# A change to a kernel

A Trainium2 kernel in Tile for eight cores. Each change is traced through the code before it is run; then its result is given, and at the end why.

## The inputs

From the reference program:

~~~python
D_MODEL = 1024
BATCH = 1
SEQ = 2048
DEPTH = 1
DEC_BATCH = 1
DEC_SEQ = 512
PAST_LEN = 128
HEAD_DIM = 64
A_HEADS = 8
A_WIDTH = A_HEADS * HEAD_DIM
B_HEADS = 4
B_QK_WIDTH = 2 * B_HEADS * HEAD_DIM
B_WIDTH = B_HEADS * 2 * HEAD_DIM
D_MIX = A_WIDTH + B_WIDTH
IN_SPLITS = (A_WIDTH, A_WIDTH, A_WIDTH, A_WIDTH, B_QK_WIDTH, B_QK_WIDTH, B_WIDTH, B_WIDTH)
D_IN_PROJ = A_WIDTH * 4 + B_QK_WIDTH * 2 + B_WIDTH * 2
DILATED_PATTERNS = ((128, 1), (512, 4), (2048, 16))
BAND_BLOCK = 64
DENSE_Q_BLOCK = 128
ROPE_THETA = 500000.0
ROPE_DIM = HEAD_DIM // 4
NORM_EPS = 1e-6
MASK_VALUE = -1e30
kernel_name = "hybrid_dilated_diff_encoder"
_drawn_inputs = setup_float32
def setup_float32(seed: int = 0) -> dict:
    key = jax.random.key(0)
    ks = jax.random.split(key, 16)
    f32 = jnp.float32
    return {
        "x_prompt": jax.random.normal(ks[0], (BATCH, SEQ, D_MODEL), f32),
        "x_sample": jax.random.normal(ks[1], (DEC_BATCH, DEC_SEQ, D_MODEL), f32),
        "c_prompt": jax.random.normal(ks[2], (BATCH, D_MODEL), f32),
        "c_sample": jax.random.normal(ks[3], (DEC_BATCH, D_MODEL), f32),
        "w_in": jax.random.normal(ks[4], (DEPTH, D_MODEL, D_IN_PROJ), f32) * D_MODEL ** -0.5,
        "w_out": jax.random.normal(ks[5], (DEPTH, D_MIX, D_MODEL), f32) * D_MIX ** -0.5,
        "g_pre": 1.0 + 0.02 * jax.random.normal(ks[6], (DEPTH, D_MODEL), f32),
        "g_post": 1.0 + 0.02 * jax.random.normal(ks[7], (DEPTH, D_MODEL), f32),
        "w_ada": jax.random.normal(ks[8], (DEPTH, D_MODEL, 3 * D_MODEL), f32) * (0.5 * D_MODEL ** -0.5),
        "b_ada": 0.01 * jax.random.normal(ks[9], (DEPTH, 3 * D_MODEL), f32),
        "lam_q1": 0.1 * jax.random.normal(ks[10], (DEPTH, HEAD_DIM), f32),
        "lam_k1": 0.1 * jax.random.normal(ks[11], (DEPTH, HEAD_DIM), f32),
        "lam_q2": 0.1 * jax.random.normal(ks[12], (DEPTH, HEAD_DIM), f32),
        "lam_k2": 0.1 * jax.random.normal(ks[13], (DEPTH, HEAD_DIM), f32),
        "g_sub": 1.0 + 0.02 * jax.random.normal(ks[14], (DEPTH, 2 * HEAD_DIM), f32),
    }
def setup_float32(seed=0):
    import zlib
    import numpy as np
    out = dict(_drawn_inputs(seed))
    spreads = {}
    factors = {'g_pre': 6.734,
     'g_post': 8.0,
     'b_ada': 3.918,
     'lam_q1': 8.0,
     'lam_q2': 3.569,
     'g_sub': 8.0}
    for name, (base, spread) in spreads.items():
        noise = np.random.default_rng([zlib.crc32(name.encode()), seed]).standard_normal(out[name].shape)
        drawn = base * np.exp(spread * noise) if base else spread * noise
        out[name] = __import__('jax').numpy.asarray(drawn.astype(out[name].dtype))
    for name, factor in factors.items():
        out[name] = (out[name] * factor).astype(out[name].dtype)
    return out
def setup_inputs():
    return {k: jnp.asarray(v).astype(jnp.bfloat16) for k, v in setup_float32(0).items()}
~~~

## The kernel

This version passes the check below. Parts that the changes do not touch are left out, as marked.

~~~python
import math
import numpy as np
import concourse.bass as bass
import concourse.tile as tile
from concourse import mybir
F32 = mybir.dt.float32
BF = mybir.dt.bfloat16
HF = mybir.dt.float16
ALU = mybir.AluOpType
ACT = mybir.ActivationFunctionType
AX = mybir.AxisListType
GROUP = [list(range(8))]
D = 1024
# ... lines 14 to 19 left out
SCALE = 0.125
# ... lines 21 to 43 left out
def _masks():
# ... lines 45 to 50 left out
    band = np.abs(c - n) <= 64
    same = (c - n) % 4 == 0
    m[:, 256:384] = np.where(band, 0.0, NEG)
    m[:, 384:512] = np.where(band | same, 0.0, NEG)
    m[:, 512:640] = band.astype(np.float32) + same.astype(np.float32)
    for j in (640, 896):
        m[:, j:j + 128] = np.where(n >= c, 0.0, NEG)
# ... lines 58 to 68 stand in the diff
        t = 0.0
        for d in u.get("deps", ()):
# ... lines 71 to 91 stand in the diff
                self.slots[tag].remove(min(self.slots[tag]))
# ... lines 93 to 109 stand in the diff
def kernel(tc, ins, outs):
    nc = tc.nc
    V, S, G, T, Y = nc.vector, nc.scalar, nc.gpsimd, nc.tensor, nc.sync
    lam_init = 0.8 - 0.6 * math.exp(0.0)
    import contextlib
    with contextlib.ExitStack() as st:
        P1 = st.enter_context(tc.tile_pool(name="const", bufs=1))
        W2 = st.enter_context(tc.tile_pool(name="work", bufs=2))
        PB = st.enter_context(tc.tile_pool(name="psb", bufs=2, space=bass.MemoryType.PSUM))
        PX = st.enter_context(tc.tile_pool(name="psx", bufs=2, space=bass.MemoryType.PSUM))
        PS = st.enter_context(tc.tile_pool(name="pss", bufs=2, space=bass.MemoryType.PSUM))
# ... lines 121 to 123 left out
        DR = st.enter_context(tc.tile_pool(name="dr", bufs=1, space=bass.MemoryType.DRAM))
        st.enter_context(nc.allow_non_contiguous_dma(reason="small strided loads"))
# ... lines 126 to 136 left out
        S.dma_start(crow[0:8, :], ins["c_prompt"][0].rearrange("(k p) -> k p", p=128))
        S.dma_start(crow[8:16, :], ins["c_sample"][0].rearrange("(k p) -> k p", p=128))
        wada = PE_.tile([128, 8, 384], BF, name="wada", tag="wh")
        Y.dma_start(wada[:], ins["w_ada"][0].rearrange("(k p) c -> p k c", p=128))
        xo = PE_.tile([128, 3, D], BF, name="xo", tag="xv")
# ... lines 142 to 180 left out
        def open_block(n, shared):
            nonlocal cc
            cc = block.enter_context(tc.collective(replica_groups=GROUP, sems=n, shared_outs=shared))
            sems[:] = list(cc.sems)
        open_block(6, [modall[:], hb_f, ha_f, vr_f, recv0[:]])
        def send(out_t, in_t, **pattern):
            rs, c = sems.pop(0), cc
# ... lines 188 to 209 left out
        def own_norm(j):
# ... lines 211 to 217 left out
            pt = PX.tile([128, 8, 128], HF, name="pt", tag="ex") if j == 1 else PB.tile([128, 8, 128], HF, name="pt", tag="big")
# ... lines 219 to 272 left out
        got_a = send(ha_f, hTa[:].rearrange("p k t -> p (k t)"), repeat="R p f -> S p R f")
        V.tensor_scalar(gs8[:], gsT[:], 0.5 * (1.0 - lam_init), None, op0=ALU.mult)
        V.tensor_tensor(lt[:], lamv[:, 0::2, :], lamv[:, 1::2, :], op=ALU.mult)
        V.tensor_reduce(l2[:], lt[:], axis=AX.X, op=ALU.add)
        S.activation(l2[:], l2[:], ACT.Exp)
        V.tensor_tensor(nlam[:], l2[:, 1:2], l2[:, 0:1], op=ALU.subtract)
        V.tensor_scalar(nlam[:], nlam[:], -lam_init, None, op0=ALU.add)
# ... lines 280 to 284 left out
        lowQB = P1.tile([128, 2560], HF, name="lowQB")
# ... lines 286 to 295 left out
        G.memset(lowQB[64:128, :], 0.0)
# ... lines 297 to 300 left out
        Y.dma_start(vd[PO + 2048 + 256:SO, :], zer[0:64, 0, :])
        Y.dma_start(vd[SO + 512:PADDED, :], zer[0:64, 0, :])
        vsd = DR.tile([512, 129], BF, name="vsd")
        vBs = P1.tile([128, 4, 129], BF, name="vBs")
        got_b()
        got_a()
        od = Order(big=2, ex=2, sm=2, PT=2, qk=3, pe=6, fin=1)
# ... lines 308 to 313 stand in the diff
                for n in range(2):
                    def emit(j=j, n=n):
                        r = rows[j]
                        ht, off, sq = dst[j]
                        pv = PB.tile([128, 512], F32, name="pv", tag="big")
                        for k in range(8):
                            T.matmul(pv[0:r], ht[:, k, off:off + r], wv[:, k, 512 * n:512 * n + 512],
                                     start=(k == 0), stop=(k == 7))
                        if n == 0:
                            S.copy(vsend[0:r, :, j, 0:64], pv[0:r].rearrange("p (h e) -> p h e", h=8))
                        else:
                            vb = pv[0:r].rearrange("p (h e) -> p h e", h=4)
                            V.tensor_copy(vsend[0:r, 0::2, j, 65:193], vb)
                            S.copy(vsend[0:r, 1::2, j, 65:193], vb)
                    yield unit(emit, [("PE", 2.1), ("A", .5)] if n == 0 else [("PE", 2.1), ("V", .6), ("A", .5)],
                               deps=["hTa" if j == 1 else "hTb", "wv%d" % n], slot="big",
                               sets={"vown": 0.0} if (j, n) == (1, 1) else {})
            def emit():
                send(vr_f, vsend[:].rearrange("p r t f -> p r (t f)"), rearrange="R P S F -> S P R F")()
            yield unit(emit, [("P", .1)], deps=["vown"], sets={"vrecv": 9.0})
        hS = PE_.tile([128, 8, 512], HF, name="hS", tag="wh")
        def th_hs():
            def emit():
                for k in range(0, 8, 2):
                    V.tensor_copy(hS[:, k:k + 2, :].rearrange("p k (r t) -> p k r t", r=8),
                                  hallb[:, :, k:k + 2, 128:192].rearrange("p r k t -> p k r t"))
            yield unit(emit, [("V", 1.4)], deps=["hallb"], sets={"hS": 0.0})
        qks = {}
        def th_mm():
            for g in (4, 0, 1, 2, 3):
                for h in range(2):
                    def emit(g=g, h=h):
                        if h == 0:
                            qks[g] = WE.tile([128, 4, 256], HF, name="qk", bufs=3)
                        pp = PX.tile([128, 2, 256], F32, name="pp", tag="ex")
                        for v in range(2):
                            u = 2 * h + v
                            for k in range(8):
                                hh = hS[:, k, 128 * u:128 * u + 128] if g == 4 else \
                                    (hallb if g < 2 else halla)[:, (4 * g + u) % 8, k, 0:128]
                                T.matmul(pp[:, v, :], hh, wq[:, k, :], start=(k == 0), stop=(k == 7))
                        S.copy(qks[g][:, 2 * h:2 * h + 2, :], pp[:])
                    yield unit(emit, [("PE", 2.1), ("A", .5)], slot="ex", hold=[("qk", "qk%d" % g)] if h == 0 else [],
                               deps=["wq", "hS" if g == 4 else ("hallb" if g < 2 else "halla")],
                               sets={"mm%d" % g: 0.0} if h else {})
        def th_tr():
            for g in (4, 0, 1, 2, 3):
# ... lines 361 to 371 left out
                def trans(a, g=g):
# ... lines 373 to 392 left out
                    cp = V.tensor_copy if a == 0 else S.copy
                    cp(q_lo, src(lo, False))
                    S.copy(k_up, src(up, plain))
                    for o_, i_, p_ in ((q_up, q_lo, False), (k_lo, k_up, plain)):
                        if g < 4 and not p_:
                            for hh in range(2):
                                Y.dma_start(o_[:, hh], i_[:, hh])
                        else:
                            Y.dma_start(o_, i_)
                yield unit(lambda g=g, trans=trans: trans(1), [("PE", .6), ("A", .5), ("A", .5), ("Y", 1.6)], slot="sm",
                           deps=["rope%d" % g], sets={"B%d" % g: 4.5})
                yield unit(lambda g=g, trans=trans: trans(0), [("PE", .6), ("V", .35), ("A", .5), ("Y", 2.4)], slot="sm",
                           deps=["rope%d" % g], drop=["qk%d" % g], sets={"A%d" % g: 4.5, "tr%d" % g: 0.0})
        def th_values():
            def emit():
                for t in range(2):
                    for h in range(2):
                        c = PO + 1024 * t + 512 * h
                        Y.dma_start(vd[c:c + 512, :].rearrange("(r i) d -> i r d", i=64),
                                    vrecv[64 * h:64 * h + 64, :, t, 0:65])
                Y.dma_start(vd[SO:SO + 512, :].rearrange("(r i) d -> i r d", i=64), vrecv[0:64, :, 2, 0:65])
                Y.dma_start(vsd[:, :].rearrange("(r i) d -> i r d", i=64), vrecv[0:64, :, 2, 65:194])
            yield unit(emit, [("Y", 3.5)], deps=["vrecv", "tr3"], sets={"vd": 2.5})
        wg = P1.tile([128, 8, D], BF, name="wg", tag="wgv")
        GT = P1.tile([128, 8, 320], BF, name="GT")
        wo_box = []
        def th_gates():
            def emit():
                S.dma_start(wg[:, :, 0:512], w_r[:, :, 1536:2048])
# ... lines 422 to 438 stand in the diff
                wo_box.append(wo)
                Y.dma_start(wo[:], ins["w_out"][0].rearrange("(k p) c -> p k c", p=128))
            yield unit(emit, [("Y", .6)], deps=["G"], sets={"wo": 9.0})
        def cols(base, start, n, step):
            a = base + start
            return slice(a, a + (n - 1) * step + 1, step)
        def qtiles(seq):
            groups = []
            if seq == 0:
                for b0 in range(0, 16, 4):
                    groups.append(("W", [dict(L=16, b=b, r=0, dil=1, mi=b) for b in range(b0, b0 + 4)]))
                for r in range(4):
                    groups.append(("W", [dict(L=4, b=b, r=r, dil=4, mi=16 + 4 * r + b) for b in range(4)]))
                for r0 in range(0, 16, 4):
                    groups.append(("F", [dict(r=r, dil=16, mi=32 + r) for r in range(r0, r0 + 4)]))
            else:
                groups.append(("W", [dict(L=4, b=b, r=0, dil=1, mi=b) for b in range(4)]))
                groups.append(("H", [dict(r=r, dil=4, mi=4 + r) for r in range(4)]))
            return groups
        QO = (0, 2048)
        KO = (PO, SO)
        def qsel(tl, seq, kind, d):
            b = d.get("b", 0)
            return tl[:, cols(QO[seq], d["r"] + 128 * b * d["dil"], 128, d["dil"])]
        def ksel(tl, seq, kind, d, start, n):
            return tl[:, cols(KO[seq], d["r"] + start * d["dil"], n, d["dil"])]
        mAs = [P1.tile([128, 48], HF, name="mA0"), P1.tile([128, 8], HF, name="mA1")]
        def span(kind, d):
            lo, hi = 0, 256 if kind == "W" else 128
            if kind == "W":
# ... lines 469 to 478 stand in the diff
                half, o = i % 2, (i // 2) * w
# ... lines 480 to 485 stand in the diff
                half, o = i % 2, (i // 2) * w
                jk = W2.tile([128, 256], BF, name="jk")
                V.tensor_tensor_reduce(out=jk[:, lo:hi], in0=pm[:, half, o + lo:o + hi], in1=mask[:, lo:hi],
# ... lines 489 to 497 stand in the diff
            x = {}
            def one():
                x["pr"] = pr = PB.tile([n, 2, 512], F32, name="pr", tag="big")
                for u in range(4):
                    T.matmul(pr[:, 0, 128 * u:128 * u + 128], m[:, u:4 * n:4], nidf[:], start=True, stop=True)
                for r in range(4):
                    T.matmul(pr[:, 1, r::4], m[:, 4 * n + n * r:4 * n + n * r + n], nidf[:], start=True, stop=True)
                if seq == 0:
                    x["p2"] = p2 = PS.tile([n, 512], F32, name="pr2", tag="sm")
                    for i in range(32):
                        T.matmul(p2[:, 16 * i:16 * i + 16], nidf[:, i::32], m[:, 32:48], start=True, stop=True)
                with tc.high_priority():
                    if seq == 0:
                        mm1 = P1.tile([n, 512], F32, name="mm1")
                        V.tensor_copy(mm1[:], pr[:, 0, :])
                        V.tensor_tensor(mm1[:], mm1[:], pr[:, 1, :], op=ALU.min)
# ... lines 514 to 516 left out
                    else:
                        V.tensor_copy(lowQA[64:65, 2048:2560], pr[:, 0, :])
                        V.tensor_tensor(lowQA[64:65, 2048:2560], lowQA[64:65, 2048:2560], pr[:, 1, :], op=ALU.min)
            if seq == 0:
                yield unit(one, [("PE", 1.5), ("V", 1.8), ("Y", .6)], slot="big", hold=[("sm", "mxsm")], drop=["mxsm"],
                           sets={"mrowA0": 2.5})
            else:
                yield unit(one, [("PE", .6), ("V", 1.2)], slot="big", sets={"mrowA1": 0.0})
        ngs = [P1.tile([128, 4], HF, name="ng%d" % a) for a in range(5)]
        mxs = [P1.tile([128, 4, 2], F32, name="mx%d" % a) for a in range(4)]
# ... lines 527 to 589 stand in the diff
        WE3 = st.enter_context(tc.tile_pool(name="pework", bufs=6, reuse_waits="tile"))
        WO = st.enter_context(tc.tile_pool(name="owork", bufs=2, reuse_waits="tile"))
        WL = st.enter_context(tc.tile_pool(name="latework", bufs=2, reuse_waits="tile"))
        vd1 = PL.tile([128, 17, 65], BF, name="vd1")
        vd4 = PL.tile([128, 5, 4, 65], BF, name="vd4")
        vd16 = PL.tile([128, 16, 65], BF, name="vd16")
        vs1 = PL.tile([128, 5, 65], BF, name="vs1")
        vs4 = PL.tile([128, 4, 65], BF, name="vs4")
        gg = PL.tile([128, 2, 1152], F32, name="gg")
        xr = PL.tile([128, 3, D], BF, name="xr")
        def th_late():
            def emit():
                Y.dma_start(vd1[:], vd[PO - 64:PO - 64 + 17 * 128, :].rearrange("(c p) d -> p c d", p=128))
                Y.dma_start(vd4[:].rearrange("p c r d -> p c (r d)"),
                            vd[0:2560, :].rearrange("(c i r) d -> i c (r d)", c=5, r=4))
                Y.dma_start(vd16[:].rearrange("p r d -> p (r d)"), vd[PO:PO + 2048, :].rearrange("(j r) d -> j (r d)", r=16))
                Y.dma_start(vs1[:], vd[SO - 64:SO - 64 + 5 * 128, :].rearrange("(c p) d -> p c d", p=128))
                Y.dma_start(vs4[:].rearrange("p r d -> p (r d)"), vd[SO:SO + 512, :].rearrange("(j r) d -> j (r d)", r=4))
                Y.dma_start(vBs[:], vsd[:, :].rearrange("(c p) d -> p c d", p=128))
            yield unit(emit, [("Y", 3.0)], deps=["vd"], sets={"vlate": 4.0, "vBs": 4.0})
            def emit():
                for i, (r, sq) in enumerate(((slice(0, 128), 0), (slice(0, 64), 0), (slice(64, 128), 1))):
                    n = r.stop - r.start
                    s = min(i, 1)
                    g3 = gd[:, :].rearrange("(r s b) f -> s r (b f)", s=2, b=3)[sq, 5:8, :]
                    Y.dma_start(gg[r, s, :].rearrange("p (r x) -> p r x", r=3), g3.unsqueeze(0).to_broadcast([n, 3, 384]))
                for j, p, c in ((0, 0, 0), (0, 64, 1), (1, 0, 2), (1, 64, 4), (2, 0, 3)):
                    Y.dma_start(xr[p:p + 64, j, :], xrow(c))
            yield unit(emit, [("Y", 5.0)], deps=["mrowA0", "wo"], sets={"ggl": 7.0})
            def emit():
                for s in range(2):
                    G.tensor_tensor(gg[:, s, 128:], gg[:, s, 128:], gpost[:], op=ALU.mult)
            yield unit(emit, [("P", 4.1)], deps=["ggl"], sets={"gg": 0.0})
        send4 = PL.tile([64, 8, 192], HF, name="send4")
        sends = [tl[0:64, 0:1536].rearrange("p (r f) -> p r f", r=8) for tl in (upQA, upKA, upQB, upKB)] + [send4[:]]
        recvs = [recv0[0:64], recv0[64:128], recv1[0:64], recv2[:], recv1[64:128]]
        def scores(blocks, mask):
            pm = PX.tile([128, 512], F32, name="px", tag="ex")
            pe = WE3.tile([128, 512], BF, name="pe")
# ... lines 629 to 636 stand in the diff
                seq = 1 if a == 4 else 0
                q0 = 512 * a
                jobs = []
                pieces = []
                for dil in (1, 4):
                    if seq and dil == 4:
                        break
                    for i in range(4):
                        if i % 2 == 0:
                            bl, jb = [], []
                        b, r = (4 * a + i, 0) if dil == 1 else (a, i)
                        if seq:
                            b, r = i, 0
                        qs = lowQA[:, cols(q0, 128 * i if dil == 1 else i, 128, dil)]
                        for u in range(2):
                            o = 256 * (i % 2) + 128 * u
                            s0 = 128 * b - 64 + 128 * u
                            bl.append((lowKA[:, cols(KO[seq], r + s0 * dil, 128, dil)], qs, o, 128))
                            vt = vs1[:, b + u, :] if seq else (vd1[:, b + u, :] if dil == 1 else vd4[:, b + u, r, :])
                            oc = slice(128 * i, 128 * i + 128) if dil == 1 else slice(i, 512, 4)
                            jb.append((vt, o, 128, oc))
                        if i % 2:
                            pieces.append((bl, mK, jb, False))
                bl, jb = [], []
                for r in range(4 if seq else 16):
                    if seq:
                        bl.append((lowKA[:, cols(KO[1], r, 128, 4)], lowQA[:, cols(q0, r, 128, 4)], 128 * r, 128))
                        jb.append((vs4[:, r, :], 128 * r, 128, slice(r, 512, 4)))
                    else:
                        bl.append((lowKA[:, cols(KO[0], r, 128, 16)], lowQA[:, cols(q0, r, 32, 16)], 32 * r, 32))
                        jb.append((vd16[:, r, :], 32 * r, 32, slice(r, 512, 16)))
                mask = mH.unsqueeze(1).to_broadcast([128, 4, 128]) if seq else \
# ... lines 669 to 701 stand in the diff
                seq = 1 if a == 4 else 0
                c0 = 512 * a
# ... lines 704 to 718 stand in the diff
            for a in order:
                seq = 1 if a == 4 else 0
# ... lines 721 to 738 stand in the diff
        def th_x(order):
            for i, a in enumerate(order):
                def emit(i=i, a=a):
                    if i == 2:
                        block.close()
                        ogs.extend(WO.tile([128, 8, D], BF, name="o%d" % j, tag="o") for j in range(2))
                        open_block(5, [recv1[:], recv2[:], ogs[0][:], ogs[1][:]])
                    send(recvs[a], sends[a], rearrange="R P S F -> S P R F")()
                yield unit(emit, [("P", .3)], deps=["AV%d" % a, "D%d" % a], sets={"recv%d" % a: 5.0})
        GCOL = ((128, 192), (0, 256), (64,))
        def th_fin(j, deps):
# ... lines 750 to 752 left out
            def emit():
                x["y"] = y = WF.tile([128, D], BF, name="y")
                G.tensor_copy(y[0:r, 0:512].rearrange("p (h e) -> p h e", h=8), rv[0:r, :, 0:64])
                x["dd"] = dd = WF.tile([128, 4, 128], F32, name="dd")
                V.scalar_tensor_tensor(dd[0:r], rv[0:r, 1::2, 64:192], nlam[0:r], rv[0:r, 0::2, 64:192],
                                       op0=ALU.mult, op1=ALU.add)
                x["sv"] = sv = W2.tile([128, 4], F32, name="sv")
                junk = W2.tile([128, D], BF, name="junk", tag="junk")
                for h in range(4):
                    S.activation(junk[0:r, 0:128], dd[0:r, h, :], ACT.Square, accum_out=sv[0:r, h:h + 1])
                V.tensor_scalar(sv[0:r], sv[0:r], 1.0 / 128, EPS, op0=ALU.mult, op1=ALU.add)
                G.tensor_tensor(sv[0:r], sv[0:r], mhalf[0:r], op=ALU.pow)
            yield unit(emit, [("V", .7), ("A", 1.3), ("V", .1), ("P", 1.0)], deps=deps, hold=[("fin", "fin%d" % j)], sets={"f%d" % j: 0.0})
            def emit():
                V.tensor_tensor(x["y"][0:r, 512:1024].rearrange("p (h e) -> p h e", h=4), x["dd"][0:r],
                                x["sv"][0:r].unsqueeze(2).to_broadcast([r, 4, 128]), op=ALU.mult)
            yield unit(emit, [("V", .65)], deps=["f%d" % j], sets={"fy%d" % j: 0.0})
            def emit():
                x["yT"] = yT = WF.tile([128, 8, 128], BF, name="yT")
                pt = PS.tile([128, 8, 128], BF, name="pty", tag="sm")
                for k in range(8):
                    T.transpose(pt[:, k, 0:r], x["y"][0:r, 128 * k:128 * k + 128], idb[0:r, 0:r])
                for i, c in enumerate(GCOL[j]):
                    V.tensor_tensor(yT[:, :, 64 * i:64 * i + 64], pt[:, :, 64 * i:64 * i + 64], GT[:, :, c:c + 64], op=ALU.mult)
            yield unit(emit, [("PE", .6), ("V", .7)], slot="sm", deps=["fy%d" % j, "G"], sets={"fT%d" % j: 0.0})
            def emit():
# ... lines 779 to 784 left out
                else:
                    pg = PB.tile([128, 2, 512], F32, name="pgo", tag="big")
                    pgs = [pg[0:r, n, :] for n in range(2)]
                for n in range(2):
# ... lines 789 to 791 left out
                    S.activation(junk[0:r, 512 * n:512 * n + 512], pgs[n], ACT.Square, scale=1.0 / 32, accum_out=ss[0:r, n:n + 1])
                    V.tensor_tensor(tt[0:r, n, :], pgs[n], gg[0:r, min(j, 1), 128 + 512 * n:640 + 512 * n], op=ALU.mult)
                V.tensor_scalar(ss[0:r, 0:1], ss[0:r, 0:1], ss[0:r, 1:2], EPS, op0=ALU.add, op1=ALU.add)
                G.tensor_tensor(ss[0:r, 0:1], ss[0:r, 0:1], mhalf[0:r, 0:1], op=ALU.pow)
                V.scalar_tensor_tensor(ot[0:r], tt[0:r].rearrange("p a b -> p (a b)"), ss[0:r, 0:1], xr[0:r, j, :], op0=ALU.mult, op1=ALU.add)
            yield unit(emit, [("PE", 4.2), ("A", .6), ("V", .9), ("P", .6), ("V", 1.2)], hold=[("big", "pg%d" % j)] if j < 2 else [], drop=["fin%d" % j] + (["pg%d" % j] if j < 2 else []),
                       deps=["fT%d" % j, "wo", "gg"], sets={"fo%d" % j: 0.0})
            def emit():
                o0, ot = outs[0][0], x["ot"]
                if j == 2:
                    block.close()
                    o2 = WO.tile([64, 8, D], BF, name="o2", tag="o")
                    open_block(1, [o2[:]])
                    send(o2[:], ot[0:r], repeat="R p f -> S p R f")()
                    Y.dma_start(o0[1536:2048, :].rearrange("(r i) d -> i r d", r=8), o2[:])
                    return
                o = ogs[j]
                send(o[:], ot[:], repeat="R p f -> S p R f")()
                for h, d in enumerate((0, 512) if j == 0 else (1024, None)):
                    dst_ = outs[1][0] if d is None else o0[d:d + 512, :]
                    Y.dma_start(dst_.rearrange("(r i) d -> i r d", r=8), o[64 * h:64 * h + 64])
            yield unit(emit, [("P", .3), ("Y", 1.0)], deps=["fo%d" % j], sets={"out%d" % j: 15.0})
        order = (0, 1, 4, 2, 3)
        od.add(th_late())
        od.add(th_exp(order), 0.1)
        od.add(th_av(order), 0.2)
        od.add(th_dil(order), 0.0)
        od.add(th_x(order))
        od.add(th_fin(0, ["recv0", "recv1"]), 0.0)
# ... lines 821 to 823 stand in the diff
~~~

## The check

Each version is built for the chip and then run in the instruction-level simulator with its race detector on. The run must end, and the outputs must be finite and agree with the reference within bounds. A version can fail by a data race, a semaphore race, a deadlock, NaN or inf, wrong values, a read of memory that it has not written, or a refusal by the build. The simulator fills memory that was never written with NaN and refuses most reads of bytes that still belong to an earlier tile. Tile gives a tile its slot at its first write; tiles of one tag take their slots in the order in which the code first writes them, while other ready work may be reordered; a deadlock over slots is found when the kernel is built.

## Change 1, to the kernel above

~~~diff
--- before.py
+++ after.py
@@ -58,11 +58,12 @@
         m[:, j + 128:j + 256] = np.where(n <= c, 0.0, NEG)
     return m.astype(ml_dtypes.bfloat16)
 class Order:
+    GAP = 0.12
     def __init__(self, **slots):
         self.free = dict.fromkeys(("PE", "A", "V", "P", "Y"), 0.0)
         self.ev, self.held = {}, {}
         self.slots = {k: [0.0] * n for k, n in slots.items()}
-        self.threads = []
+        self.threads, self.pending = [], []
     def add(self, gen, pen=0.0):
         self.threads.append([pen, gen, next(gen, None)])
     def start(self, u):
@@ -71,21 +72,47 @@
             if d not in self.ev:
                 return None
             t = max(t, self.ev[d])
+        need = {}
         for tag in [u.get("slot")] + [a[0] for a in u.get("hold", ())]:
             if tag:
-                if not self.slots[tag]:
-                    return None
-                t = max(t, min(self.slots[tag]))
-        return max(t, self.free[u["st"][0][0]])
+                need[tag] = need.get(tag, 0) + 1
+        for tag, n in need.items():
+            if len(self.slots[tag]) < n:
+                return None
+            t = max(t, sorted(self.slots[tag])[n - 1])
+        return max(t, self.free[u["st"][0][0][0]])
+    def part(self, u, i, t):
+        u["emit"][i]()
+        for e, d in u["st"][i]:
+            t = max(t, self.free[e]) + d
+            self.free[e] = t
+            t += self.GAP
+        if i + 1 < len(u["emit"]):
+            self.pending.append((t, u, i + 1))
+            return
+        if u.get("slot"):
+            self.slots[u["slot"]].append(t)
+        for name in u.get("drop", ()):
+            self.slots[self.held.pop(name)].append(t)
+        for name, lat in u.get("sets", {}).items():
+            self.ev[name] = max(self.ev.get(name, 0.0), t + lat)
     def run(self, until=None):
-        while self.threads and not (until and until()):
+        while (self.threads or self.pending) and not (until and until()):
             best = None
+            for p in self.pending:
+                t = max(p[0], self.free[p[1]["st"][p[2]][0][0]])
+                if best is None or t - 0.3 < best[0]:
+                    best = (t - 0.3, t, p, None)
             for th in self.threads:
                 t = self.start(th[2])
                 if t is not None and (best is None or t + th[0] < best[0]):
-                    best = (t + th[0], t, th)
+                    best = (t + th[0], t, None, th)
             assert best, [th[2].get("deps") for th in self.threads]
-            _, t, th = best
+            _, t, p, th = best
+            if p:
+                self.pending.remove(p)
+                self.part(p[1], p[2], t)
+                continue
             u = th[2]
             tag = u.get("slot")
             if tag:
@@ -93,17 +120,7 @@
             for tg, name in u.get("hold", ()):
                 self.slots[tg].remove(min(self.slots[tg]))
                 self.held[name] = tg
-            u["emit"]()
-            for e, d in u["st"]:
-                t = max(t, self.free[e]) + d
-                self.free[e] = t
-                t += 0.08
-            if tag:
-                self.slots[tag].append(t)
-            for name in u.get("drop", ()):
-                self.slots[self.held.pop(name)].append(t)
-            for name, lat in u.get("sets", {}).items():
-                self.ev[name] = max(self.ev.get(name, 0.0), t + lat)
+            self.part(u, 0, t)
             th[2] = next(th[1], None)
             if th[2] is None:
                 self.threads.remove(th)
@@ -308,6 +325,8 @@
         od.free.update(PE=15.0, A=17.0, V=18.5, P=30.0, Y=19.0)
         od.ev.update(hTb=17.2, hTa=18.5, wv0=11.0, wv1=17.5, hallb=27.0, halla=36.0, wq=27.0, zero=0.0)
         def unit(emit, st, **kw):
+            if not isinstance(emit, list):
+                emit, st = [emit], [st]
             return dict(emit=emit, st=st, **kw)
         def th_vown():
             for j in (0, 2, 1):
@@ -422,17 +441,21 @@
                 S.dma_start(wg[:, :, 512:1024], w_r[:, :, 3584:4096])
             yield unit(emit, [("A", 1.2)], deps=["vown"], sets={"wg": 9.0})
             for f in range(8):
-                def emit(f=f):
+                x = {}
+                def emit(f=f, x=x):
                     pg = PS.tile([128, 320], F32, name="pg", tag="sm")
                     for k in range(8):
                         T.matmul(pg[:, 0:128], wg[:, k, 128 * f:128 * f + 128], hTa[:, k, :], start=(k == 0), stop=(k == 7))
                     for k in range(8):
                         T.matmul(pg[:, 128:320], wg[:, k, 128 * f:128 * f + 128], hTb[:, k, :], start=(k == 0), stop=(k == 7))
+                    x["pg"] = pg
+                def emit2(f=f, x=x):
+                    pg = x["pg"]
                     th = W2.tile([128, 320], F32, name="th")
                     S.activation(th[:], pg[:], ACT.Tanh, scale=0.5)
                     V.scalar_tensor_tensor(GT[:, f, :], th[:], 1.0, pg[:], op0=ALU.add, op1=ALU.mult)
                     G.tensor_scalar(GT[:, f, :], GT[:, f, :], gs8[:] if f >= 4 else 0.5, None, op0=ALU.mult)
-                yield unit(emit, [("PE", 1.35), ("A", .35), ("V", .4), ("P", 1.0)], deps=["wg"], slot="sm",
+                yield unit([emit, emit2], [[("PE", 1.4)], [("A", .32), ("V", .4), ("P", 1.0)]], deps=["wg"], slot="sm",
                            sets={"G": 0.0} if f == 7 else {})
             def emit():
                 wo = P1.tile([128, 8, D], BF, name="wo", tag="wgv")
@@ -469,10 +492,9 @@
                 lo = 64 if d["b"] == 0 else 0
                 hi = 192 if d["b"] == d["L"] - 1 else 256
             return lo, hi
-        def dil_max_group(seq, kind, grp):
+        def dil_max_group(seq, kind, grp, x):
             w = 256 if kind == "W" else 128
-            m = mAs[seq]
-            pm = PB.tile([128, 2, 512], F32, name="pm", tag="big")
+            x["pm"] = pm = PB.tile([128, 2, 512], F32, name="pm", tag="big")
             for i, d in enumerate(grp):
                 lo, hi = span(kind, d)
                 start = 128 * d["b"] - 64 if kind == "W" else 0
@@ -480,6 +502,9 @@
                 q, k = (upQA[64:128], upKA[64:128]) if half else (lowQA[0:64], lowKA[0:64])
                 T.matmul(pm[:, half, o + lo:o + hi], qsel(q, seq, kind, d),
                          ksel(k, seq, kind, d, start + lo, hi - lo), start=True, stop=True)
+        def dil_max_red(seq, kind, grp, x):
+            w = 256 if kind == "W" else 128
+            m, pm = mAs[seq], x["pm"]
             mask = {"W": mW, "F": mF, "H": mH}[kind]
             for i, d in enumerate(grp):
                 lo, hi = span(kind, d)
@@ -489,9 +514,11 @@
                                        scale=1.0, scalar=-3e38, op0=ALU.add, op1=ALU.max,
                                        accum_out=m[:, d["mi"]:d["mi"] + 1])
         def dil_units(seq, groups, deps):
-            for kind, grp in groups:
-                yield unit(lambda kind=kind, grp=grp: dil_max_group(seq, kind, grp),
-                           [("PE", .5), ("V", 1.35 if kind == "W" else .9)], deps=deps, slot="big")
+            for gi, (kind, grp) in enumerate(groups):
+                x = {}
+                yield unit([lambda kind=kind, grp=grp, x=x: dil_max_group(seq, kind, grp, x),
+                            lambda kind=kind, grp=grp, x=x: dil_max_red(seq, kind, grp, x)],
+                           [[("PE", .62)], [("V", 1.4 if kind == "W" else .95)]], deps=deps, slot="big", sets={"dm%d_%d" % (seq, gi): 0.0})
         def dil_fin(seq):
             n = 4 if seq == 0 else 1
             m = mAs[seq]
@@ -527,63 +554,70 @@
         def max_units(a, hh):
             c0 = 512 * a
             for u in range(0, 4, 2 if a == 4 else 1):
-                def emit(u=u):
+                x = {}
+                def emit2(u=u, x=x):
+                    pm = x["pm"]
+                    if a == 4:
+                        V.tensor_reduce(ngs[a][:, u:u + 2], pm[:], axis=AX.X, op=ALU.max, negate=True)
+                    else:
+                        V.tensor_reduce(mxs[a][:, u, hh:hh + 1], pm[:].rearrange("p a b -> p (a b)"), axis=AX.X, op=ALU.max)
+                def emit(u=u, x=x):
                     q = slice(c0 + 128 * u, c0 + 128 * u + 128)
                     pm = PB.tile([128, 2, 512], F32, name="pm", tag="big")
+                    x["pm"] = pm
                     if a == 4:
                         q2 = slice(c0 + 128 * u + 128, c0 + 128 * u + 256)
                         T.matmul(pm[:, 0, :], lowQB[0:64, q], lowKB[0:64, 2048:2560], start=True, stop=True)
                         T.matmul(pm[:, 1, :], upQB[64:128, q2], upKB[64:128, 2048:2560], start=True, stop=True)
-                        V.tensor_reduce(ngs[a][:, u:u + 2], pm[:], axis=AX.X, op=ALU.max, negate=True)
                     else:
                         k = 1024 * hh
                         T.matmul(pm[:, 0, :], lowQB[0:64, q], lowKB[0:64, k:k + 512], start=True, stop=True)
                         T.matmul(pm[:, 1, :], upQB[64:128, q], upKB[64:128, k + 512:k + 1024], start=True, stop=True)
-                        V.tensor_reduce(mxs[a][:, u, hh:hh + 1], pm[:].rearrange("p a b -> p (a b)"), axis=AX.X, op=ALU.max)
                 deps = ["B4"] if a == 4 else ["B%d" % g for g in range(2 * max(hh, a // 2) + 2)]
-                yield unit(emit, [("PE", .45), ("V", 1.13)], deps=deps, slot="big")
+                yield unit([emit, emit2], [[("PE", .62)], [("V", 1.13)]], deps=deps, slot="big", sets={"mx%d%d%d" % (a, hh, u): 0.0})
         def max_fin(a):
             c0 = 512 * a
+            x = {}
             def emit():
                 if a < 4:
                     V.tensor_reduce(ngs[a][:], mxs[a][:], axis=AX.X, op=ALU.max, negate=True)
-            yield unit(emit, [("V", .1)], sets={"ng%d" % a: 0.0})
+            yield unit(emit, [("V", .1)], sets={"ng%d" % a: 0.0},
+                       deps=["mx%d0%d" % (a, u) for u in (0, 2)] if a == 4 else ["mx%d%d%d" % (a, h, u) for h in range(2) for u in range(4)])
             def emit():
                 pr = PS.tile([1, 512], HF, name="prb", tag="sm")
                 for u in range(4):
                     T.transpose(pr[:, 128 * u:128 * u + 128], ngs[a][:, u:u + 1], idh[:])
-                S.copy(lowQB[64:65, c0:c0 + 512], pr[:])
-            yield unit(emit, [("PE", .6), ("A", .5)], deps=["ng%d" % a], slot="sm", sets={"mrowB%d" % a: 0.0})
+                x["pr"] = pr
+            def emit2():
+                S.copy(lowQB[64:65, c0:c0 + 512], x["pr"][:])
+            yield unit([emit, emit2], [[("PE", .3)], [("A", .48)]], deps=["ng%d" % a], slot="sm", sets={"mrowB%d" % a: 0.0})
         def th_max():
             g0, g1 = qtiles(0), qtiles(1)
             yield from max_units(4, 0)
             yield from max_units(0, 0)
             yield from max_fin(4)
             yield from dil_units(1, g1, ["A4"])
-            od.ev["dm1"] = od.free["V"]
             yield from max_units(0, 1)
             yield from max_fin(0)
             yield from dil_units(0, g0, ["A0", "A1", "A2", "A3"])
-            od.ev["dm0"] = od.free["V"]
             for a in (1, 2, 3):
                 yield from max_units(a, 0)
                 yield from max_units(a, 1)
                 yield from max_fin(a)
         def th_dil_fin(seq, dep):
             for u in dil_fin(seq):
-                u.setdefault("deps", []).append(dep)
+                u.setdefault("deps", []).extend(dep)
                 yield u
         od.add(th_vown(), -1.0)
         od.add(th_hs())
         od.add(th_mm(), 0.3)
         od.add(th_tr())
         od.add(th_max(), 0.1)
-        od.add(th_dil_fin(1, "dm1"))
-        od.add(th_dil_fin(0, "dm0"))
+        od.add(th_dil_fin(1, ["dm1_0", "dm1_1"]))
+        od.add(th_dil_fin(0, ["dm0_%d" % i for i in range(12)]))
         od.add(th_values())
         od.add(th_gates(), 0.4)
         od.run(until=lambda: "B3" in od.ev and "A3" in od.ev)
-        start.close()
         early.close()
         PL = st.enter_context(tc.tile_pool(name="late", bufs=1, reuse_waits="tile"))
         WF = st.enter_context(tc.tile_pool(name="fin", bufs=1, reuse_waits="tile"))
@@ -629,8 +663,7 @@
             T.matmul(pm[:], idb[:], mask, start=True, stop=False, skip_group_check=True)
             for k, q, o, n in blocks:
                 T.matmul(pm[:, o:o + n], k, q, start=False, stop=True, skip_group_check=True)
-            S.activation(pe[:], pm[:], ACT.Exp, scale=SCALE)
-            return pe
+            return pm, pe
         AFTER = {0: [], 1: ["E10"], 4: ["E11"], 2: ["E20"], 3: ["E21"]}
         def th_dil(order):
             for a in order:
@@ -669,33 +702,42 @@
                     mF[:, 32 * a:32 * a + 32].unsqueeze(1).to_broadcast([128, 16, 32])
                 pieces.append((bl, mask, jb, seq == 1))
                 for i, (bl, mask, jb, count) in enumerate(pieces):
-                    def emit(bl=bl, mask=mask, jb=jb, count=count):
-                        pe = scores(bl, mask)
+                    x = {}
+                    def emit(bl=bl, mask=mask, x=x):
+                        x["s"] = scores(bl, mask)
+                    def emit2(jb=jb, count=count, x=x, jobs=jobs):
+                        pm, pe = x["s"]
+                        S.activation(pe[:], pm[:], ACT.Exp, scale=SCALE)
                         if count:
                             pv = pe[:].rearrange("p (a n) -> p a n", n=128)
                             V.tensor_tensor(pv, pv, cH.unsqueeze(1).to_broadcast([128, 4, 128]), op=ALU.mult)
                         jobs.extend((pe,) + j for j in jb)
-                    yield unit(emit, [("PE", .6), ("A", .52)] + ([("V", .35)] if count else []), slot="ex",
+                    yield unit([emit, emit2], [[("PE", .62)], [("A", .48)] + ([("V", .35)] if count else [])], slot="ex",
                                hold=[("pe", "pe%d_%d" % (a, i))], deps=["mrowA%d" % seq] + AFTER[a], sets={"P%d_%d" % (a, i): 0.0})
                 box = {}
                 def emit():
                     po = PS.tile([65, 512], F32, name="po", tag="sm")
                     for i, (p, vt, o, n, oc) in enumerate(jobs):
                         T.matmul(po[:, oc], vt, p[:, o:o + n], start=(i == 0), stop=(i == len(jobs) - 1), skip_group_check=True)
+                    box["po"] = po
+                def emit2(box=box):
                     box["ob"] = PL.tile([65, 512], F32, name="ob")
-                    S.copy(box["ob"][:], po[:])
-                yield unit(emit, [("PE", 1.6), ("A", .5)], slot="sm", deps=["vlate"] + ["P%d_%d" % (a, i) for i in range(len(pieces))],
+                    S.copy(box["ob"][:], box["po"][:])
+                yield unit([emit, emit2], [[("PE", 1.4)], [("A", .5)]], slot="sm", deps=["vlate"] + ["P%d_%d" % (a, i) for i in range(len(pieces))],
                            drop=["pe%d_%d" % (a, i) for i in range(len(pieces))], sets={"ob%d" % a: 0.0})
                 def emit():
                     pt = PS.tile([128, 4, 65], F32, name="pot", tag="sm")
                     for u in range(4):
                         T.transpose(pt[:, u, :], box["ob"][:, 128 * u:128 * u + 128], idf[0:65, 0:65])
+                    box["pt"] = pt
+                def emit2(a=a, box=box):
+                    pt = box["pt"]
                     rc = W2.tile([128, 4, 1], F32, name="rc4")
                     V.reciprocal(rc[:], pt[:, :, 64:65])
                     for h in range(2):
                         r = slice(64 * h, 64 * h + 64)
                         V.tensor_tensor(sends[a][:, h::2, 0:64], pt[r, :, 0:64], rc[r].to_broadcast([64, 4, 64]), op=ALU.mult)
-                yield unit(emit, [("PE", .35), ("V", .8)], slot="sm", deps=["ob%d" % a], sets={"D%d" % a: 0.0})
+                yield unit([emit, emit2], [[("PE", .3)], [("V", .8)]], slot="sm", deps=["ob%d" % a], sets={"D%d" % a: 0.0})
         pts_ = {}
         def th_exp(order):
             for a in order:
@@ -704,15 +746,17 @@
                 k0, nk = (2048, 4) if seq else (0, 16)
                 for e in range(2):
                     for kk in range(0, nk, 2):
-                        def emit(e=e, kk=kk):
+                        x = {}
+                        def emit2(a=a, e=e, kk=kk, x=x):
+                            S.activation(pts_[a, e][:, kk:kk + 2, :], x["pm"][:], ACT.Exp, scale=SCALE)
+                        def emit(e=e, kk=kk, x=x):
                             if kk == 0:
                                 pts_[a, e] = WL.tile([128, 16, 256], BF, name="PT")
-                            pm = PX.tile([128, 2, 256], F32, name="px", tag="ex")
+                            pm = x["pm"] = PX.tile([128, 2, 256], F32, name="px", tag="ex")
                             for u in range(2):
                                 T.matmul(pm[:, u, :], lowKB[:, k0 + 128 * (kk + u):k0 + 128 * (kk + u) + 128],
                                          lowQB[:, c0 + 256 * e:c0 + 256 * e + 256], start=True, stop=True)
-                            S.activation(pts_[a, e][:, kk:kk + 2, :], pm[:], ACT.Exp, scale=SCALE)
-                        yield unit(emit, [("PE", .27), ("A", .52)], slot="ex", deps=["mrowB%d" % a],
+                        yield unit([emit, emit2], [[("PE", .27)], [("A", .48)]], slot="ex", deps=["mrowB%d" % a],
                                    hold=[("PT", "PT%d%d" % (a, e))] if kk == 0 else [],
                                    sets={"E%d%d" % (a, e): 0.0} if kk == nk - 2 else {})
         def th_av(order):
@@ -721,18 +765,20 @@
                 nk = 4 if seq else 16
                 for e in range(2):
                     for v in range(2):
-                        def emit(e=e, v=v):
-                            u = 2 * e + v
-                            po = PS.tile([128, 129], F32, name="pob", tag="sm")
+                        x = {}
+                        def emit2(a=a, e=e, v=v, x=x):
+                            u, po = 2 * e + v, x["po"]
+                            rc = W2.tile([128, 1], F32, name="rc")
+                            V.reciprocal(rc[:], po[:, 128:129])
+                            V.tensor_scalar(sends[a][:, 2 * u, 64:192], po[0:64, 0:128], rc[0:64, :], None, op0=ALU.mult)
+                            V.tensor_scalar(sends[a][:, 2 * u + 1, 64:192], po[64:128, 0:128], rc[64:128, :], None, op0=ALU.mult)
+                        def emit(e=e, v=v, x=x):
+                            po = x["po"] = PS.tile([128, 129], F32, name="pob", tag="sm")
                             for kk in range(nk):
                                 vt = vBs[:, kk, :] if seq else vrecv[:, kk % 8, kk // 8, 65:194]
                                 T.matmul(po[:], pts_[a, e][:, kk, 128 * v:128 * v + 128], vt,
                                          start=(kk == 0), stop=(kk == nk - 1))
-                            rc = W2.tile([128, 1], F32, name="rc")
-                            V.reciprocal(rc[:], po[:, 128:129])
-                            V.tensor_scalar(sends[a][:, 2 * u, 64:192], po[0:64, 0:128], rc[0:64, :], None, op0=ALU.mult)
-                            V.tensor_scalar(sends[a][:, 2 * u + 1, 64:192], po[64:128, 0:128], rc[64:128, :], None, op0=ALU.mult)
-                        yield unit(emit, [("PE", .068 * nk), ("V", .7)], slot="sm",
+                        yield unit([emit, emit2], [[("PE", .068 * nk)], [("V", .85)]], slot="sm",
                                    deps=["E%d%d" % (a, e), "vBs" if seq else "vrecv"], drop=["PT%d%d" % (a, e)] if v else [],
                                    sets={"AV%d" % a: 0.0} if e and v else {})
         ogs = []
@@ -821,3 +867,4 @@
         od.add(th_fin(1, ["recv2", "recv4"]), 0.0)
         od.add(th_fin(2, ["recv3"]), 0.5)
         od.run()
+        start.close()
~~~

### Trace

1. The hunks, in order.
 - `Order.__init__`: adds `GAP` and `pending`. No device memory.
 - `start`, `part`, `run`: slots are counted per tag, a unit may have several parts, and pending parts compete with a 0.3 bonus.
 - `unit`: wraps a single function into a list.
 - `th_gates`: split in two; `pg` (tag "sm"), `th`, `GT`.
 - `dil_max_group`/`dil_max_red`/`dil_units`: split; `pm` (tag "big"), `jk`, `mAs`; new events `dm<seq>_<i>`.
 - `max_units`, `max_fin`: split; `pm` ("big"), `mxs`, `ngs`, `prb` ("sm"), row 64 of `lowQB`; new events `mx...`.
 - `th_max`/`th_dil_fin`: event names become lists. `start.close()` moves from before `early.close()` to after the last `od.run()`.
 - `scores`, `th_dil`: the Exp leaves `scores`; `px` ("ex"), `pe`, `po` and `pot` ("sm"), `ob`, `sends`.
 - `th_exp`, `th_av`: split; `px` ("ex"), `PT`, `pob` ("sm"), `rc`, `sends`.

2. Indexing in the scheduler. A plain unit has `emit=[emit]` and `st=[[("PE",.6),...]]`, so `u["st"][0][0][0]` is "PE". A pending tuple is `(t, u, i + 1)`, and `p[1]["st"][p[2]][0][0]` for the gates gives "A". `self.free[e]` therefore receives an engine name in both places. `best` has four members in both branches and is unpacked as four. These match.

3. Can more tiles of a tag be live than buffers? `run` removes the slot before part 0. `part` returns early with `return` while a part remains, and `self.slots[u["slot"]].append(t)` runs only after the last part. With `big=2`, the first `max_units` unit takes slot one and the second takes slot two. A third finds `len(self.slots[tag]) < n` and gets None until an `emit2` has been emitted. So at most two `pm` tiles are live in emission order, and a reduce stands before the write of the third tile. The same count covers "ex" (2) and "sm" (2). `dil_fin(0)` takes one big and one sm through `hold`/`drop`; it is a single part, so both return at once. No slot cycle arises.

4. Units whose PSUM use is not in the count: `th_fin(2)` has an empty `hold` in its output unit, and lines 779 to 784 that choose its banks are left out. Could its tiles fall between a part 0 and a part 1? Its chain starts from `recv3`, set by `th_x` at i=4, which depends on `AV3` and `D3`. With `order = (0, 1, 4, 2, 3)`, a=3 is the last trip of both threads. By then exp, AV and the dilated pieces have finished their second parts. The gates precede too, because `fT2` depends on `G`. The other `th_fin` units are single-part. Nothing is left open around it.

5. Late binding. Part 0 runs before `next(th[1], None)`, so a bare closure in part 0 sees its own trip. Part 1 can run later. Gates: `f=f, x=x`. `max_units`: `u=u, x=x`, with `a` and `hh` belonging to one generator frame per call. `max_fin`: `x` and `c0` per call. Dilated: lambdas bind `kind, grp, x`. `th_dil`: `jb, count, x, jobs=jobs`, and `box=box`, `a=a` for the later ones. `th_exp`: `a, e, kk, x`. `th_av`: `a, e, v, x`. Each `x = {}` is made inside the loop or per call. No trip reads another's tile.

6. Events set only by the last unit of several. `E%d%d` is set at `kk == nk - 2`, `AV%d` at e=v=1, `G` at f=7. Could the last second part be emitted before an earlier one, so that a consumer is emitted before a write of `PT`, `sends` or `GT`? First parts all use PE, whose `free` only rises, so an earlier unit's pending time is lower. Both then take `max(p[0], free)` for the same engine. The comparison is strictly `<`, and `pending` is in insertion order, so a tie goes to the earlier one. For exp, kk=0, 2, ..., 14 leave in order. For AV the four units leave as (0,0), (0,1), (1,0), (1,1). The event therefore follows all the writes.

7. The replaced events. `qtiles(1)` gives two groups, so `dm1_0` and `dm1_1` exist. `qtiles(0)` gives 4 + 4 + 4 = 12, so `range(12)` matches. `max_fin(4)` asks for "mx400" and "mx402"; `max_units(4, 0)` steps u by 2 and sets exactly those. For a=0, "mx000" to "mx013" are eight names set by two calls of four units. All the reductions into `mxs` precede the `ngs` reduce, and the `mA` columns are complete before `dil_fin`. No KeyError and no premature read.

8. `jobs` and `pe`. `jobs.extend` now runs in part 1. The `po` unit depends on every `P%d_%d`, set after part 1, so all tuples are present. The emission of `po` uses i=0 as the only `start`; the Trainium skill's PSUM page says that clears the bank's bits and later flagless matmuls overwrite or add by bit, so 65-row outputs with overlapping columns still sum. `pe` is allocated in part 0, but its first write is the Exp in part 1. Five pieces for a<4 and three for a=4 fit the six slots, and they are dropped after `po`. `ob` is written in `po`'s part 1 and read in part 0 of the next unit, before the next `ob`.

9. Operands: `V.reciprocal` and `V.tensor_scalar` read PSUM, `S.activation` reads PSUM, and GpSimd still touches only `GT` in SBUF. `S.copy(lowQB[64:65, ...])` sets `mrowB` after part 1, and th_exp waits for it. Two engines on one bank: Tile orders those accesses from the access history, and the split changes only the emission place.

10. Parts pending when the first run stops on `B3` and `A3`: gates, max or dilated second parts. They touch PB/PS, W2, `GT`, `gs8`, `ngs`, `mxs`, `mAs`, `lowQB` and the masks; the printed ones are in P1 or outer pools. `th_mm` and `trans`, which use `qk` and `hS`, are not split and are done by then. Closing `early` cuts none of the printed ones off.

11. `start.close()`: the lines that make `start` are left out. PSUM is already filled by PB 4, PX 2 and PS 2 banks, so it can hold no PSUM pool there. Whether it holds SBUF space or a scheduling context cannot be settled, and no total can be formed.

12. Forecast: the riskiest printed access is the AV and exp reads that rely on one last event; the strict `<` with insertion order closes it. Slots stay counted until part 1. The remaining doubt is the unseen `start`. A pass is expected.

Verdict before the run: it passes the check (chance of passing: 77 in 100).

### Result

The version passed the check.

## Why change 1 passed

A near version read memory that it had not written, or went out of bounds:

~~~text
concourse.bass_interp.WorkerFailure: Worker process crashed during simulation: 1 (exit code 1), 2 (exit code 1), 3 (exit code 1), 4 (exit code 1), 5 (exit code 1), 6 (exit code 1), 7 (exit code 1), 8 (exit code 1)
Worker 1 raised RuntimeError: Attempt to read data for sbuf tensor mx2_347 (id: 73) accessed memory that's partially uninitialized
(The other workers' errors are in this exception's `raised`, and on stderr.)
~~~

From that version to this one (the hunks that bear on the fault; 4 others are left out):

~~~diff
--- before.py
+++ after.py
@@ -575,5 +575,5 @@
                         T.matmul(pm[:, 1, :], upQB[64:128, q], upKB[64:128, k + 512:k + 1024], start=True, stop=True)
                 deps = ["B4"] if a == 4 else ["B%d" % g for g in range(2 * max(hh, a // 2) + 2)]
-                yield unit([emit, emit2], [[("PE", .62)], [("V", 1.13)]], deps=deps, slot="big")
+                yield unit([emit, emit2], [[("PE", .62)], [("V", 1.13)]], deps=deps, slot="big", sets={"mx%d%d%d" % (a, hh, u): 0.0})
         def max_fin(a):
             c0 = 512 * a
@@ -582,5 +582,6 @@
                 if a < 4:
                     V.tensor_reduce(ngs[a][:], mxs[a][:], axis=AX.X, op=ALU.max, negate=True)
-            yield unit(emit, [("V", .1)], sets={"ng%d" % a: 0.0})
+            yield unit(emit, [("V", .1)], sets={"ng%d" % a: 0.0},
+                       deps=["mx%d0%d" % (a, u) for u in (0, 2)] if a == 4 else ["mx%d%d%d" % (a, h, u) for h in range(2) for u in range(4)])
             def emit():
                 pr = PS.tile([1, 512], HF, name="prb", tag="sm")
~~~

The weakest place is the gap between `emit` and `emit2`. `part` emits the matmuls, `run` advances the thread, and the reduction into `mxs[a]` may sit in `pending` while the next unit competes.

`max_fin` reads all of `mxs[a]` in `V.tensor_reduce(ngs[a][:], mxs[a][:], ...)`. Here `max_units` sets `mx%d%d%d`, and `max_fin` lists those events in `deps`: eight names for `a < 4`, two for `a == 4`. `part` sets an event only after the last part, and `start` returns None while a name is missing. So every column is written in the emitted code before the read.

The near version had neither the `sets` nor the `deps`. Its `max_fin` scored `free["V"]` plus the 0.1 penalty, a pending reduction its own start minus 0.3. A reduction ready more than 0.4 after V was free lost, and the final reduction was emitted first.

The message fits: `mx2_347` is `mxs[2]`, "partially uninitialized". Which column was missing is not printed. The deciding rule comes from the code (emission order) and the message.

The old lines `od.ev["dm1"] = od.free["V"]` and its `dm0` twin would carry the same weakness for `mAs` once the units are split, since they run when the thread advances; whether the near version still had them is not printed, and no run shows that one failing.

The trace in hindsight. The forecast was right. Step 7 decided it: `range(12)` matches twelve groups, and the eight `mx` names precede the `ngs` reduce; the counts recompute. Step 12 ranked the exp and AV events as riskiest, while the near version broke at `mxs`, which step 7 had closed.

Step 9 is false in "GpSimd still touches only `GT`": the changed unit's `G.tensor_scalar` also reads `gs8[:]` for `f >= 4`. Step 1 puts `GAP` in `Order.__init__`, but the diff adds it to the class body; nothing turns on that.

Steps 4, 10 and 11 leaned on left-out lines: the bank choice in `th_fin(2)`, pool placement and `start`. The pass settles those doubts for the check, the later `start.close()` included; the chip was not run.

To carry over. When a unit is split into parts that a scheduler may emit apart, list every later reader of what the second part writes, and check that it waits on an event set after that part rather than on its place in the thread.
